# A change to a kernel

A Trainium2 kernel in raw Bass. Each change is traced through the code before it is run; then its result is given, and at the end why.

## The inputs

From the reference program:

~~~python
D_MODEL = 1024
BATCH = 1
SEQ = 256
DEPTH = 4
DEC_BATCH = 8
DEC_SEQ = 8
PAST_LEN = 1024
PAGE_SIZE = 128
N_MIXERS = 3
N_RWKV = (DEPTH + 2) // 3
N_MLA = (DEPTH + 1) // 3
N_MAMBA = DEPTH // 3
RW_HEAD = 64
RW_HEADS = D_MODEL // RW_HEAD
RW_DECAY_LORA = 64
RW_AAA_LORA = 64
RW_MV_LORA = 32
RW_GATE_LORA = 160
RW_LNX_EPS = 64e-5
MLA_HEADS = 16
MLA_Q_LORA = 512
MLA_KV_LORA = 256
MLA_NOPE = 64
MLA_ROPE = 32
MLA_V = 64
MLA_SCALE = 1.0 / math.sqrt(MLA_NOPE + MLA_ROPE)
ROPE_THETA = 10000.0
Q_BLOCK = 128
MB_INNER = 2 * D_MODEL
MB_HEAD = 64
MB_HEADS = MB_INNER // MB_HEAD
MB_GROUPS = 4
MB_STATE = 128
MB_CONV = 4
MB_CONV_DIM = MB_INNER + 2 * MB_GROUPS * MB_STATE
MB_IN_DIM = MB_INNER + MB_CONV_DIM + MB_HEADS
MB_CHUNK = 128
FFN_HIDDEN = 4 * D_MODEL
NORM_EPS = 1e-6
F32 = jnp.float32
kernel_name = 'hybrid_rwkv7_mla_mamba2_decode_step'
~~~

The reference program's inputs, by name, type and shape:

~~~text
x_prompt: float32 [1, 256, 1024]
x_sample: float32 [8, 8, 1024]
cache_mla_ckv: float32 [1, 80, 128, 256]
cache_mla_kpe: float32 [1, 80, 128, 32]
state_rwkv_wkv: float32 [2, 8, 16, 64, 64]
state_rwkv_shift: float32 [2, 8, 1024]
state_ssm: float32 [1, 8, 32, 64, 128]
state_conv: float32 [1, 8, 3, 3072]
page_table: int32 [8, 8]
norm_mix: float32 [4, 1024]
norm_ffn: float32 [4, 1024]
ffn_w1: float32 [4, 1024, 4096]
ffn_w2: float32 [4, 4096, 1024]
rwkv_mu: float32 [2, 6, 1024]
rwkv_w_rkv: float32 [2, 3, 1024, 1024]
rwkv_w0: float32 [2, 1024]
rwkv_w1: float32 [2, 1024, 64]
rwkv_w2: float32 [2, 64, 1024]
rwkv_a0: float32 [2, 1024]
rwkv_a1: float32 [2, 1024, 64]
rwkv_a2: float32 [2, 64, 1024]
rwkv_v0: float32 [1, 1024]
rwkv_v1: float32 [1, 1024, 32]
rwkv_v2: float32 [1, 32, 1024]
rwkv_g1: float32 [2, 1024, 160]
rwkv_g2: float32 [2, 160, 1024]
rwkv_k_k: float32 [2, 1024]
rwkv_k_a: float32 [2, 1024]
rwkv_r_k: float32 [2, 16, 64]
rwkv_lnx_w: float32 [2, 1024]
rwkv_lnx_b: float32 [2, 1024]
rwkv_w_o: float32 [2, 1024, 1024]
mla_w_in: float32 [1, 1024, 800]
mla_q_norm: float32 [1, 512]
mla_kv_norm: float32 [1, 256]
mla_w_uq: float32 [1, 512, 16, 96]
mla_w_uk: float32 [1, 256, 16, 64]
mla_w_uv: float32 [1, 256, 16, 64]
mla_qn_norm: float32 [1, 64]
mla_qr_norm: float32 [1, 32]
mla_kn_norm: float32 [1, 64]
mla_kr_norm: float32 [1, 32]
mla_w_o: float32 [1, 1024, 1024]
mamba_w_in: float32 [1, 1024, 5152]
mamba_conv_w: float32 [1, 4, 3072]
mamba_conv_b: float32 [1, 3072]
mamba_dt_bias: float32 [1, 32]
mamba_a_log: float32 [1, 32]
mamba_d: float32 [1, 32]
mamba_norm: float32 [1, 2048]
mamba_w_o: float32 [1, 2048, 1024]
~~~

## The kernel

This version passes the check below. Parts that the changes do not touch are left out, as marked.

~~~python
from contextlib import ExitStack
import numpy as np
import concourse.bass as bass
from concourse import mybir
from concourse.alu_op_type import AluOpType as ALU
F32 = mybir.dt.float32
F32R = mybir.dt.float32r
I32 = mybir.dt.int32
ACT = mybir.ActivationFunctionType
AX = mybir.AxisListType.X
P = 128
C = 1024
KT = C // P
TP, NB, TS = 256, 8, 8
T = TP + NB * TS
DEPTH = 4
PAST, PAGE, POOL = 1024, 128, 80
NPG = PAST // PAGE
# ... lines 19 to 24 left out
NEG = -1.0e30
RING = 3
SPLIT = 3
ARENA = 35400
W = KT * T
CONST_COLS = {}
def make_constants():
# ... lines 32 to 52 left out
    half = 16
# ... lines 54 to 84 left out
    add("eps", np.tile(np.float32([EPS, 64e-5, 64 * EPS]), (P, 1)))
# ... lines 86 to 123 left out
        self.sem, self.key, self.old, self.new, self.n = sem, key, old, new, 0
    def tick(self, *name, also=()):
        self.n += 1
        self.new[(self.key, name)] = self.n
        for other in also:
            self.new[(self.key, other)] = self.n
        return self.sem, 1
    def at(self, *name):
        if self.old is None:
            return self.sem, 1
        return self.sem, self.old[(self.key, name)]
class Kit:
    def __init__(self, nc, ctx, io, old):
        self.nc, self.ctx, self.io, self.old, self.new = nc, ctx, io, old, {}
# ... lines 138 to 151 left out
        self.ps = ctx.enter_context(nc.psum_tensor("banks", [P, 8, 512], F32))
# ... lines 153 to 156 left out
    def const(self, name, rows=slice(0, P)):
        c, n = CONST_COLS[name]
        return self.consts[rows, c:c + n]
    def eps(self, i, rows=slice(0, P)):
        return self.const("eps", rows)[:, i:i + 1]
# ... lines 162 to 168 left out
    def sem(self, name):
        self.stage += 1
        return self.ctx.enter_context(self.nc.semaphore(f"{name}{self.stage}"))
    def at(self, offset, *shape, rows=P):
        n = int(np.prod(shape))
        assert offset + n <= self.arena_size, (offset, shape)
        a = self.arena[0:rows, offset:offset + n]
        if len(shape) == 2:
            a = a.rearrange("p (a b) -> p a b", a=shape[0])
        elif len(shape) == 3:
            a = a.rearrange("p (a b c) -> p a b c", a=shape[0], b=shape[1])
        return a
    def rounded(self, offset, *shape):
        n = int(np.prod(shape))
        assert offset + n <= self.arena_size and offset % 8 == 0, (offset, shape)
        self.views += 1
        a = self.nc.alloc_sbuf_tensor_at(f"rounded{self.views}", [P, n], F32R, offset=self.arena_address + 4 * offset)[:, :]
        if len(shape) == 2:
            a = a.rearrange("p (a b) -> p a b", a=shape[0])
        elif len(shape) == 3:
            a = a.rearrange("p (a b c) -> p a b c", a=shape[0], b=shape[1])
        return a
# ... lines 191 to 207 left out
class Split:
    def __init__(self, k, parts, act_did, pe_did, vec_did):
        self.k, self.parts, self.act_did, self.pe_did, self.vec_did = k, parts, act_did, pe_did, vec_did
    def raw(self, i):
        p, half = self.parts[i]
        return self.k.ring[:, p % RING, 8 * half:8 * half + 8, :]
    def hi(self, act, i):
# ... lines 215 to 221 left out
    def lo(self, vec, i):
# ... lines 223 to 230 left out
    def product(self, out, i, t, x_hi, x_lo, start, stop):
        mm, k = self.k.nc.tensor.matmul, self.k
        hi, lo = k.w_hi[:, i % SPLIT, t, :], k.w_lo[:, i % SPLIT, t, :]
        mm(out, hi, x_hi, start=start, stop=False)
        mm(out, hi, x_lo, start=False, stop=False)
        return mm(out, lo, x_hi, start=False, stop=stop)
def round_act(k, act, act_did, vec_did, src, hi, n, name, step="xh"):
# ... lines 238 to 240 left out
def rest_vec(k, vec, act_did, vec_did, src, hi, lo, n, step="xl", of="xh"):
# ... lines 242 to 244 left out
def norm_act(k, act, act_did, pe_did, sq, rs, split=None):
# ... lines 246 to 249 left out
    k.nc.scalar.activation(rs, k.bank(7, T), ACT.Sqrt, bias=k.eps(0)).then_inc(*act_did.tick("root"))
# ... lines 251 to 253 left out
        ins = k.nc.tensor.matmul(k.bank(7, T), k.const("mean1024"), sq[:, i * T:(i + 1) * T], start=i == 0, stop=i == KT - 1)
# ... lines 255 to 262 left out
def stage_load(k):
    nc, io = k.nc, k.io
# ... lines 265 to 276 left out
def stage_ffn(k, l):
    nc = k.nc
    act_did, pe_did, vec_did = k.tallies("act", "pe", "vec")
# ... lines 280 to 284 left out
    sq = k.arena[:, 2 * W:3 * W]
# ... lines 286 to 391 left out
RW = dict(R=0, K=W, V=2 * W, LW=3 * W, A=4 * W, G=5 * W, SG=5 * W, DX=6 * W, XM=7 * W, LH=11 * W,
          AR=6 * W, BK=8 * W, TMP=10 * W)
def stage_rwkv_project(k, l, j):
    nc, io = k.nc, k.io
    act_did, pe_did, vec_did = k.tallies("act", "pe", "vec")
# ... lines 397 to 412 left out
    sq = k.arena[:, RW["G"]:RW["G"] + W]
# ... lines 414 to 426 left out
    with nc.Block() as block:
# ... lines 428 to 488 left out
        def _(pe):
            norm_pe(k, pe, act_did, pe_did, sq)
            for n, (what, m) in enumerate(plan):
# ... lines 492 to 503 left out
                if what in mix_of:
                    src = mixed if what == "hv" else raw_mix[mix_of[what]]
                    for i in range(KT):
                        if what != "hv":
                            pe.wait_ge(*vec_did.at("mix", mix_of[what], i))
                        if what == "hv":
                            if i == 0:
                                k.wait_panel(pe, lb)
                            o, lhs = out[32:64, :], k.tile(lb, i)[:, 32:64]
                        elif what == "hw":
                            if i == 0:
                                k.wait_panel(pe, la)
                            o, lhs = out[0:64, :], k.tile(la, i)[:, 0:64]
                        elif what == "ha":
                            o, lhs = out[64:128, :], k.tile(la, i)[:, 64:128]
                        elif what == "hg":
                            o, lhs = out, k.tile(la, 8 + i)
                        else:
                            o, lhs = out[0:32, :], k.tile(lb, i)[:, 0:32]
# ... lines 523 to 541 left out
        def _(act):
# ... lines 543 to 551 left out
            for n, (what, m) in enumerate(plan):
# ... lines 553 to 568 left out
                else:
                    bias = {"SG": "v0", "LW": "w0", "A": "a0"}[what]
# ... lines 571 to 575 left out
def stage_rwkv_prepare(k, j):
    nc = k.nc
    act_did, pe_did, vec_did, pool_did = k.tallies("act", "pe", "vec", "pool")
    R, K, V, LW, A = (k.arena[:, RW[n]:RW[n] + W] for n in ("R", "K", "V", "LW", "A"))
    T1, T2, T3 = (k.arena[:, RW["TMP"] + i * W:RW["TMP"] + (i + 1) * W] for i in range(3))
    T4 = k.normed[:, :]
    AR = k.at(RW["AR"], KT * NCK, P)
    BK = k.at(RW["BK"], KT * NCK, P)
# ... lines 584 to 624 left out
            v.tensor_tensor(T2, LW, K, ALU.mult).then_inc(*vec_did.tick("rk"))
# ... lines 626 to 630 left out
            nc.gpsimd.tensor_tensor(T4, T3, LW, ALU.subtract).then_inc(*pool_did.tick("before"))
# ... lines 632 to 656 left out
def stage_rwkv_scan(k, j):
    nc, io = k.nc, k.io
    act_did, pe_did, vec_did, pool_did = k.tallies("act", "pe", "vec", "pool")
# ... lines 660 to 662 left out
    AR = k.at(RW["AR"], KT * NCK, P)
    BK = k.at(RW["BK"], KT * NCK, P)
# ... lines 665 to 681 left out
    x0, S = (k.normed[:, 1024 + 512 * i:1536 + 512 * i].rearrange("p (a b) -> p a b", a=KT) for i in range(2))
    pc = k.at(k.arena_size - 96, KT, 12)
    bcols = [slice(CK, P), slice(0, CK)]
    half = [slice(0, 64), slice(64, 128)]
# ... lines 686 to 728 left out
                        ins = nc.tensor.transpose(k.ps[:, 4 * g, (f % 4) * P:(f % 4 + 1) * P], BK[:, f * NCK + c, :], k.const("ident"))
# ... lines 730 to 883 left out
                        v.tensor_tensor(TT[g], TT[g], b3(g, 2)[:, 0:4, :], ALU.add).then_inc(*vec_did.tick("T", c, g, lev))
# ... lines 885 to 906 left out
                        v.tensor_tensor(S[:, fs, :], S[:, fs, :], bc(pc[:, fs, c], CK), ALU.mult).then_inc(*vec_did.tick("S", c, g))
# ... lines 908 to 932 left out
def stage_rwkv_output(k, j):
    nc = k.nc
    act_did, pe_did, vec_did, pool_did = k.tallies("act", "pe", "vec", "pool")
    p0 = k.panel
    k.panel += 4
    Y, BON, G = (k.at(RW[n], KT, T) for n in ("K", "R", "G"))
    flat = lambda a: a.rearrange("p a b -> p (a b)")
    SQ, RS = k.at(RW["AR"], KT, T), k.at(RW["BK"], KT, T)
# ... lines 941 to 944 left out
    with nc.Block() as block:
# ... lines 946 to 960 left out
        def _(act):
# ... lines 962 to 966 left out
            nc.scalar.activation(RS, allbanks, ACT.Sqrt, bias=k.eps(1)).then_inc(*act_did.tick("root"))
# ... lines 968 to 970 left out
        def _(vec):
            v = nc.vector
            vec.wait_ge(*pe_did.at("mean"))
            v.tensor_tensor(Y, Y, allbanks, ALU.subtract).then_inc(*vec_did.tick("centred"))
            for i in range(SPLIT):
                split.lo(vec, i)
            vec.wait_ge(*act_did.at("root"))
            v.reciprocal(RS, RS).then_inc(*vec_did.tick("rs"))
# ... lines 979 to 992 left out
HEADS = 16
ML, _o = {}, 0
for _n, _s in (("WUK", 2048), ("WUKT", 2048), ("WUV", 2048), ("CN", 2 * T), ("KPE", T), ("QN", KT * T), ("QP", 4 * T),
               ("OT", KT * T), ("KN", KT * TP), ("VT", 2 * C), ("REST", 0)):
    ML[_n] = _o
# ... lines 998 to 1000 left out
def stage_mla_project(k, l):
    nc, io = k.nc, k.io
    act_did, pe_did, vec_did = k.tallies("act", "pe", "vec")
    landed = k.sem("mla_weights")
    stored = k.sem("mla_stored")
    p0 = k.panel
    k.panel += 7
    wuk, wuv = k.at(ML["WUK"], 2, C), k.at(ML["WUV"], 2, C)
    CN, KPE, QN, QP = k.at(ML["CN"], 2, T), k.at(ML["KPE"], T), k.at(ML["QN"], KT, T), k.at(ML["QP"], 4, T)
# ... lines 1010 to 1014 left out
    SQ = k.at(o + 7 * T, KT, T)
# ... lines 1016 to 1033 left out
    with nc.Block() as block:
        @block.sync
        def _(sp):
            sp.dma_start(flat(wuk), io["w_uk"]).then_inc(landed, 16)
            sp.dma_start(flat(k.at(ML["WUKT"], 8, 256)), io["w_ukT"]).then_inc(landed, 16)
            sp.dma_start(flat(wuv), io["w_uv"]).then_inc(landed, 16)
            k.load_panels(sp, vec_did, p0, 7)
            sp.wait_ge(*vec_did.at("cn", 1))
            sp.dma_start(io["ckv"], flat(CN)).then_inc(stored, 16)
            sp.wait_ge(*vec_did.at("kpe"))
            sp.dma_start(io["kpe"], KPE[0:32, :]).then_inc(stored, 16)
            sp.wait_ge(stored, 32)
        @block.tensor
        def _(pe):
# ... lines 1048 to 1050 left out
            for n, (what, m) in enumerate(kinds):
                if what == "qn" and m == 0:
# ... lines 1053 to 1057 left out
                    mm(k.bank(6, T), k.const("mean32"), SQ[:, 6, :], start=True, stop=True).then_inc(*pe_did.tick("lat"))
# ... lines 1059 to 1061 left out
                    pe.wait_ge(landed, 48)
# ... lines 1063 to 1073 left out
                elif what in ("qn", "qp"):
                    part = 7 + (n - 7) // 2
# ... lines 1076 to 1085 left out
                else:
                    t, half = m // 2, m % 2
# ... lines 1088 to 1108 left out
        def _(act):
# ... lines 1110 to 1112 left out
            for n, (what, m) in enumerate(kinds):
# ... lines 1114 to 1119 left out
                s.activation(dst, src, ACT.Copy).then_inc(*act_did.tick("t", n))
# ... lines 1121 to 1124 left out
                if what == "kp":
# ... lines 1126 to 1128 left out
                    s.activation(SQ[:, 6, :], KA, ACT.Square).then_inc(*act_did.tick("sqa"))
                    act.wait_ge(*pe_did.at("lat"))
                    act.wait_ge(*vec_did.at("x", KT - 1))
                    s.activation(r3, k.ps[:, 4:7, 0:T], ACT.Sqrt, bias=k.eps(0)).then_inc(*act_did.tick("rlat"))
                    round_act(k, act, act_did, vec_did, lambda i: QA[:, i, :], qh, 4, "qan", "qh")
            act.wait_ge(*act_did.at("t", len(kinds) - 1))
            s.activation(flat(SQ), flat(QN), ACT.Square).then_inc(*act_did.tick("sqn"))
            s.activation(flat(SP4), flat(QP), ACT.Square)
            s.activation(flat(SK), flat(KN), ACT.Square).then_inc(*act_did.tick("sqp"))
            act.wait_ge(*pe_did.at("qstat"))
            s.activation(RQ, k.ps[:, :, 0:T], ACT.Sqrt, bias=k.eps(0)).then_inc(*act_did.tick("rootq"))
# ... lines 1140 to 1144 left out
        def _(vec):
# ... lines 1146 to 1153 left out
            v.reciprocal(r3, r3).then_inc(*vec_did.tick("r3"))
# ... lines 1155 to 1160 left out
            for i in range(2):
                v.scalar_tensor_tensor(CN[:, i, :], CA[:, i, :], k.param("kv_norm", i), r3[:, 1, :], ALU.mult, ALU.mult)\
# ... lines 1163 to 1170 left out
            for i in range(7 + SPLIT, len(parts)):
                split.lo(vec, i)
            vec.wait_ge(*act_did.at("rootq"))
            v.reciprocal(RQ, RQ).then_inc(*vec_did.tick("rq"))
# ... lines 1175 to 1177 left out
            v.reciprocal(RP, RP).then_inc(*vec_did.tick("rp"))
            vec.wait_ge(*vec_did.at("rp"))
            v.scalar_tensor_tensor(QP, QP, k.param("qr"), RP, ALU.mult, ALU.mult).then_inc(*vec_did.tick("qpn"))
            v.reciprocal(RK, RK).then_inc(*vec_did.tick("rk"))
            vec.wait_ge(*vec_did.at("rk"))
# ... lines 1183 to 1189 left out
def stage_mla_prompt(k):
    nc = k.nc
    act_did, pe_did, vec_did, pool_did = k.tallies("act", "pe", "vec", "pool")
    KPE, QN, QP = k.at(ML["KPE"], T), k.at(ML["QN"], KT, T), k.at(ML["QP"], 4, T)
    KN, VT, OT = k.at(ML["KN"], KT, TP), k.at(ML["VT"], 2, C), k.at(ML["OT"], KT, T)
    o = ML["REST"]
    S = [k.at(o + 1024 * i, 4, 256) for i in range(2)]
# ... lines 1197 to 1200 left out
    def head(g, i):
        h = (g % 4) * 4 + (i % 2) * 2 + i // 2
        return h, h // 2, slice(64 * (h % 2), 64 * (h % 2) + 64)
    with nc.Block() as block:
        @block.tensor
        def _(pe):
            mm = nc.tensor.matmul
            def scores(g):
# ... lines 1209 to 1212 left out
                pe.wait_ge(*pool_did.at("qm", g))
# ... lines 1214 to 1219 left out
            def values(g):
# ... lines 1221 to 1224 left out
                for i in range(4):
                    for kt in range(qt + 1):
                        ins = nc.tensor.transpose(k.ps[:, 4 + i // 2, ((i % 2) * 2 + kt) * P:((i % 2) * 2 + kt + 1) * P],
                                                  S[g % 2][:, i, kt * P:(kt + 1) * P], k.const("ident"))
# ... lines 1229 to 1244 left out
        def _(pool):
            nc.gpsimd.memset(QM[0], 0.0)
            nc.gpsimd.memset(QM[1], 0.0).then_inc(*pool_did.tick("zero"))
            pool.wait_ge(*pool_did.at("zero"))
            for g in range(NG):
                if g >= 2:
                    pool.wait_ge(*pe_did.at("s", g - 2))
                for a in range(4):
                    rows = slice(32 * a, 32 * a + 32)
                    ins = nc.gpsimd.tensor_copy(QM[g % 2][rows, a, :], QP[rows, g % 4, (g // 4) * P:(g // 4 + 1) * P])
                ins.then_inc(*pool_did.tick("qm", g))
        @block.vector
        def _(vec):
            v = nc.vector
            for g in range(NG):
                qt = g // 4
                Sg = S[g % 2]
# ... lines 1262 to 1270 left out
                v.tensor_reduce(st[:, g, 0:4], Sg[:, :, 0:(qt + 1) * P], AX, ALU.max).then_inc(*vec_did.tick("m", g))
# ... lines 1272 to 1274 left out
                v.reciprocal(st[:, g, 12:16], st[:, g, 8:12]).then_inc(*vec_did.tick("rd", g))
# ... lines 1276 to 1279 left out
        def _(act):
            s = nc.scalar
            def exps(g):
                n = (g // 4 + 1) * P
                act.wait_ge(*vec_did.at("nm", g))
                for i in range(4):
                    s.activation(S[g % 2][:, i, 0:n], S[g % 2][:, i, 0:n], ACT.Exp, bias=st[:, g, 4 + i:5 + i], scale=MLA_SCALE,
                                 accum_out=st[:, g, 8 + i:9 + i]).then_inc(*act_did.tick("e", g, i))
            def out(g):
                act.wait_ge(*pe_did.at("pt", g))
                if g >= 2:
                    act.wait_ge(*pe_did.at("o", g - 2))
                for kt in range(g // 4 + 1):
                    ins = s.activation(PT[g % 2][:, kt::2, :],
                                       k.ps[:, 4:6, :].rearrange("p a b -> p (a b)").rearrange("p (a b) -> p a b", a=8)[:, kt::2, :],
                                       ACT.Copy)
                ins.then_inc(*act_did.tick("pt", g))
                act.wait_ge(*pe_did.at("o", g))
                f = (g % 4) * 2
                s.activation(OT[:, f:f + 2, (g // 4) * P:(g // 4 + 1) * P],
                             k.ps[:, 6 + g % 2, 0:256].rearrange("p (a b) -> p a b", a=2), ACT.Copy).then_inc(*act_did.tick("o", g))
            for g in range(NG + 1):
                if g < NG:
                    exps(g)
                if g:
                    out(g - 1)
def stage_mla_sample(k):
# ... lines 1307 to 1312 stand in the diff
    pages = k.at(o, 16, 640)
    o += 16 * 640
    SQ = [k.at(o + 1024 * i, HEADS, 64) for i in range(2)]
    o += 2048
    QL = k.at(o, 2, NB, P)
    o += 2048
    QX = k.at(o, NB, P)
    o += 1024
    OL = k.at(ML_OL, 2, HEADS, 64)
# ... lines 1322 to 1327 stand in the diff
        @block.sync
        def _(sp):
            for b in range(NB):
                if b >= 2:
                    sp.wait_ge(*pe_did.at("pv", b - 2))
# ... lines 1333 to 1344 stand in the diff
            for rc in range(2):
                for h, f, r in HEAD_ROWS:
# ... lines 1347 to 1358 stand in the diff
                else:
# ... lines 1360 to 1372 stand in the diff
                mm(sc[:, P:2 * P], kp, QX[:, b, :], start=True, stop=True).then_inc(*pe_did.tick("s", n))
            def turn(b):
                pe.wait_ge(*vec_did.at("mx", b))
# ... lines 1376 to 1383 stand in the diff
                ins.then_inc(*pe_did.tick("cn", b))
            def spread(b):
                pe.wait_ge(*vec_did.at("diag", b))
                mm(k.ps[:, 6, P:2 * P], k.const("ones"), diag[:, 0:P], start=True, stop=True).then_inc(*pe_did.tick("mb", b))
            def values(b):
                pe.wait_ge(*act_did.at("e", b))
# ... lines 1390 to 1413 stand in the diff
            s = nc.scalar
            act.wait_ge(*pe_did.at("ql"))
            for rc in range(2):
                for par in range(2):
# ... lines 1418 to 1447 stand in the diff
                            .then_inc(*act_did.tick("e", b - 1))
        @block.vector
        def _(vec):
            v = nc.vector
            vec.wait_ge(*pool_did.at("zero"))
            for a in range(4):
                rows = slice(32 * a, 32 * a + 32)
# ... lines 1455 to 1472 stand in the diff
                        d = S[b % 2][0:m, kt, :]
                        v.scalar_tensor_tensor(d.rearrange("p (h q) -> p h q", h=HEADS),
                                               k.ps[0:m, 4 + n % 2, 0:P].rearrange("p (h q) -> p h q", h=HEADS), 8.0,
                                               bc(rk, TS), ALU.mult, ALU.mult).then_inc(*vec_did.tick("s0", n))
                        vec.wait_ge(*vec_did.at("s0", n))
                        v.tensor_tensor(d, d, k.ps[0:m, 4 + n % 2, P:2 * P], ALU.add).then_inc(*vec_did.tick("s", n))
                        if kt == 8:
                            vec.wait_ge(*vec_did.at("s", n))
                            dh = d.rearrange("p (h q) -> p h q", h=HEADS)
                            v.tensor_tensor(dh, dh, bcm(k.const("new8", slice(0, TS)), HEADS), ALU.add).then_inc(*vec_did.tick("new", b))
# ... lines 1483 to 1498 stand in the diff
                        for rc in range(2):
                            ins = v.tensor_tensor(OL[:, rc, :, (b - 1) * TS:b * TS],
                                                  k.ps[:, 7, rc * P:(rc + 1) * P].rearrange("p (h q) -> p h q", h=HEADS),
                                                  rden[:, 0:P].rearrange("p (h q) -> p h q", h=HEADS), ALU.mult)
# ... lines 1503 to 1509 stand in the diff
    p0 = k.panel
    k.panel += 4
    wuv, OL, OT = k.at(ML["WUV"], 2, C), k.at(ML_OL, 2, HEADS, 64), k.at(ML["OT"], KT, T)
    oh, ol = k.rounded(ML["KN"], KT, T), k.rounded(ML["KN"] + W, KT, T)
    split = out_split(k, p0, KT, act_did, pe_did, vec_did)
    with nc.Block() as block:
        @block.sync
        def _(sp):
            k.load_panels(sp, vec_did, p0, 4)
        @block.tensor
        def _(pe):
            for h, f, r in HEAD_ROWS:
                for rc in range(2):
                    ins = nc.tensor.matmul(k.ps[r, 7, f * 64:(f + 1) * 64], wuv[:, rc, h * 64:(h + 1) * 64], OL[:, rc, h, :],
                                           start=rc == 0, stop=rc == 1)
            ins.then_inc(*pe_did.tick("uv"))
            out_project_pe(k, pe, split, oh, ol, KT, lambda e, i: e.wait_ge(*vec_did.at("xl", i)))
        @block.scalar
        def _(act):
            act.wait_ge(*pe_did.at("uv"))
            nc.scalar.activation(OT[:, :, TP:T], k.ps[:, 7, :].rearrange("p (a b) -> p a b", a=KT), ACT.Copy)\
                .then_inc(*act_did.tick("uv"))
            split.hi(act, 0)
            act.wait_ge(*act_did.at("uv"))
            for i in range(KT):
                nc.scalar.activation(oh[:, i, :], OT[:, i, :], ACT.Copy).then_inc(*act_did.tick("xh", i))
            for i in range(1, SPLIT):
                split.hi(act, i)
            out_project_act(act, split)
        @block.vector
        def _(vec):
            split.lo(vec, 0)
            rest_vec(k, vec, act_did, vec_did, lambda i: OT[:, i, :], oh, ol, KT)
            for i in range(1, SPLIT):
                split.lo(vec, i)
            out_project_vec(k, vec, split, KT)
MH = 32
MT = 16
# ... lines 1548 to 1552 left out
def stage_mamba_project(k, l):
    nc, io = k.nc, k.io
    act_did, pe_did, vec_did, pool_did = k.tallies("act", "pe", "vec", "pool")
    landed = k.sem("conv_in")
    stored = k.sem("conv_stored")
    p0 = k.panel
    k.panel += 21
    XBC, ZS, DT = k.at(MB["XBC"], 24, T), k.at(MB["ZS"], MT, T), k.at(MB["DT"], T)
# ... lines 1561 to 1571 left out
    SQ = k.at(o, KT * T)
# ... lines 1573 to 1579 left out
    xh, xl = k.rounded(MB["Y"], KT, T), k.rounded(MB["Y"] + W, KT, T)
    split = Split(k, [(p0 + n // 2, n % 2) for n in range(ntile)], act_did, pe_did, vec_did)
    xt = lambda i: x[:, i * T:(i + 1) * T]
    with nc.Block() as block:
        @block.sync
        def _(sp):
            sp.dma_start(cin.rearrange("p a b -> p (a b)"), io["conv_in"]).then_inc(landed, 16)
            k.load_panels(sp, vec_did, p0, 21)
        @block.tensor
        def _(pe):
            norm_pe(k, pe, act_did, pe_did, SQ)
            for n in range(ntile):
# ... lines 1592 to 1598 left out
                ins.then_inc(*pe_did.tick("part", n))
        @block.scalar
        def _(act):
            s = nc.scalar
            norm_act(k, act, act_did, pe_did, SQ, rs, split)
            round_act(k, act, act_did, vec_did, xt, xh, KT, "x")
            for n in range(ntile):
                act.wait_ge(*pe_did.at("part", n))
# ... lines 1607 to 1609 left out
                elif n < 40:
                    i = n - 16
                    if i >= NS:
                        act.wait_ge(*vec_did.at("conv", i - NS))
                        act.wait_ge(*pool_did.at("out", i - NS))
                        act.wait_ge(*act_did.at("xbc", i - NS))
                    s.activation(acc[i % NS], b, ACT.Identity, scale=k.param("conv_w", 3 * 24 + i))
                    s.activation(rawp(i)[:, 3:TP + 3], b[:, 0:TP], ACT.Copy)
                    s.activation(raws(i)[:, :, 3:11], b[:, TP:T].rearrange("p (b t) -> p b t", b=NB), ACT.Copy)\
                        .then_inc(*act_did.tick("t", n))
                else:
                    s.activation(DT[0:MH, :], b[0:MH, :], ACT.Identity, bias=k.param("dt_bias")[0:MH, :]).then_inc(*act_did.tick("t", n))
                if n >= 17:
                    i = n - 17
                    act.wait_ge(*vec_did.at("conv", i))
                    s.activation(XBC[:, i, :], acc[i % NS], ACT.Silu, bias=k.param("conv_b", i)).then_inc(*act_did.tick("xbc", i))
                split.hi(act, n + SPLIT)
        @block.gpsimd
        def _(pool):
            for i in range(NS):
                nc.gpsimd.memset(raw[i][:, 0:3], 0.0).then_inc(*pool_did.tick("zero", i))
            for i in range(24):
                pool.wait_ge(*act_did.at("t", 16 + i))
                nc.gpsimd.tensor_copy(cout[:, i, 0:3], rawp(i)[:, TP:TP + 3])
                nc.gpsimd.tensor_copy(cout[:, i, 3:27].rearrange("p (b t) -> p b t", b=NB), raws(i)[:, :, 8:11])\
                    .then_inc(*pool_did.tick("out", i))
            pool.wait_ge(*pool_did.at("out", 23))
            nc.gpsimd.dma_start(io["conv_out"], cout.rearrange("p a b -> p (a b)")).then_inc(stored, 16)
            pool.wait_ge(stored, 16)
        @block.vector
        def _(vec):
            v = nc.vector
            for i in range(SPLIT):
                split.lo(vec, i)
            norm_vec(k, vec, act_did, vec_did, rs, f"norm_mix{l}")
            rest_vec(k, vec, act_did, vec_did, xt, xh, xl, KT)
            for n in range(16):
                split.lo(vec, n + SPLIT)
            vec.wait_ge(landed, 16)
            vec.wait_ge(*pool_did.at("zero", NS - 1))
            for i in range(24):
# ... lines 1651 to 1655 left out
                for j in range(3):
# ... lines 1657 to 1660 left out
                    v.scalar_tensor_tensor(accs(i), raws(i)[:, :, j:j + TS], w, accs(i), ALU.mult, ALU.add)\
                        .then_inc(*vec_did.tick("tap", i, j, also=[("conv", i)] if j == 2 else []))
                split.lo(vec, 16 + i + SPLIT)
def stage_mamba_decay(k):
    nc = k.nc
    act_did, pe_did, vec_did = k.tallies("act", "pe", "vec")
# ... lines 1667 to 1673 left out
    with nc.Block() as block:
        @block.scalar
        def _(act):
# ... lines 1677 to 1682 left out
            s.activation(t1, t2, ACT.Ln, bias=1.0).then_inc(*act_did.tick("ln"))
# ... lines 1684 to 1689 left out
            for f in range(MT):
                act.wait_ge(*pe_did.at("eab", f))
                s.activation(EAB[:, f, :], k.bank(f % 4, T), ACT.Copy).then_inc(*act_did.tick("eab", f))
        @block.vector
        def _(vec):
# ... lines 1695 to 1700 left out
            v.tensor_tensor_scan(AC, k.const("reset_m", slice(0, MH)), t2, 0.0, ALU.mult, ALU.add).then_inc(*vec_did.tick("ac"))
            vec.wait_ge(*vec_did.at("ac"))
            v.tensor_copy(ends[:, 0:2], AC[:, P - 1:TP:P])
            v.tensor_copy(ends[:, 2:10], AC[:, TP + TS - 1::TS]).then_inc(*vec_did.tick("ends"))
            vec.wait_ge(*vec_did.at("ends"))
            v.tensor_tensor(dg, bcm(k.const("ident", slice(0, MH))[:, 0:MH], 10), bc(ends, MH), ALU.mult).then_inc(*vec_did.tick("dg"))
            v.tensor_tensor(TE[:, 0:TP].rearrange("p (a b) -> p a b", a=2), bc(ends[:, 0:2], P),
                            AC[:, 0:TP].rearrange("p (a b) -> p a b", a=2), ALU.subtract)
            v.tensor_tensor(TE[:, TP:T].rearrange("p (a b) -> p a b", a=NB), bc(ends[:, 2:10], TS),
                            AC[:, TP:T].rearrange("p (a b) -> p a b", a=NB), ALU.subtract).then_inc(*vec_did.tick("te"))
# ... lines 1711 to 1735 left out
def stage_mamba_scan(k):
    nc, io = k.nc, k.io
    act_did, pe_did, vec_did, pool_did = k.tallies("act", "pe", "vec", "pool")
    state_in = [k.sem("ssm_in_a"), k.sem("ssm_in_b")]
    state_out = [k.sem("ssm_out_a"), k.sem("ssm_out_b")]
    prompt_out = k.sem("ssm_prompt_out")
    XBC, Y, AC = k.at(MB["XBC"], 24, T), k.at(MB["Y"], MT, T), k.at(MB["AC"], T, rows=MH)
# ... lines 1743 to 1754 left out
    with nc.Block() as block:
        @block.sync
        def _(sp):
            for b in range(2):
                sp.dma_start(flat(HB[b]), io["ssm"][b]).then_inc(state_in[b], 16)
            sp.wait_ge(*vec_did.at("HT", 1))
            sp.dma_start(io["ssm_prompt"], flat(HT)).then_inc(prompt_out, 16)
            for b in range(NB):
                sp.wait_ge(*vec_did.at("HB", b))
                sp.dma_start(io["ssm_sample"][b], flat(HB[b % 2])).then_inc(state_out[b % 2], 16)
                if b + 2 < NB:
                    sp.wait_ge(state_out[b % 2], 16 * (b // 2 + 1))
                    sp.dma_start(flat(HB[b % 2]), io["ssm"][b + 2]).then_inc(state_in[b % 2], 16)
# ... lines 1768 to 1771 left out
        def _(pe):
            mm = nc.tensor.matmul
            for c in range(3):
# ... lines 1775 to 1781 left out
                    ins = nc.tensor.transpose(k.ps[0:n, f // 4, (f % 4) * P:(f % 4 + 1) * P], XBC[:, f, tok], k.const("ident"))
                ins.then_inc(*pe_did.tick("xt", c))
                for g in range(4):
                    ins = nc.tensor.transpose(k.ps[0:n, 4, g * P:(g + 1) * P], XBC[:, 16 + g, tok], k.const("ident"))
# ... lines 1786 to 1797 left out
                def outputs(q):
# ... lines 1799 to 1807 left out
                    pe.wait_ge(*pool_did.at("m", c, q))
# ... lines 1809 to 1818 left out
                if c < 2:
                    pe.wait_ge(*pool_did.at("xdw", c))
# ... lines 1821 to 1825 left out
            pe.wait_ge(*pool_did.at("xdw", 2))
# ... lines 1827 to 1829 left out
            for b in range(NB):
                cols = slice(TP + TS * b, TP + TS * b + TS)
# ... lines 1832 to 1843 left out
        def _(act):
            s = nc.scalar
            for c in range(3):
                _, n = span[c]
                act.wait_ge(*pe_did.at("bt", c))
                s.activation(flat(BT)[0:n, :], k.bank(4)[0:n, :], ACT.Copy).then_inc(*act_did.tick("bt", c))
# ... lines 1850 to 1933 left out
def stage_mamba_output(k):
    nc = k.nc
    act_did, pe_did, vec_did = k.tallies("act", "pe", "vec")
# ... lines 1937 to 1939 left out
    SQ, RS = k.at(MB["XBC"], MT, T), k.at(MB["REST"], 4, T)
# ... lines 1941 to 1974 left out
                nc.scalar.activation(RS[:, g, :], k.bank(4 + g, T), ACT.Sqrt, bias=k.eps(0)).then_inc(*act_did.tick("root", g))
# ... lines 1976 to 2002 left out
def build(nc, old):
    io = {}
    for name, shape in INPUTS.items():
        io[name] = nc.dram_tensor(f"in_{name}", list(shape), I32 if name == "page_table" else F32, kind="ExternalInput").ap()
    for name, shape in OUTPUTS.items():
        io[name] = nc.dram_tensor(f"out_{name}", list(shape), F32, kind="ExternalOutput").ap()
# ... lines 2009 to 2114 left out
def kernel(**inputs):
# ... lines 2116 to 2125 left out
    rows = lambda w: w.reshape(2, P, C).transpose(1, 0, 2).reshape(P, 2 * C)
    a = {
# ... lines 2128 to 2136 left out
        "pages": np.concatenate([ck, ckT, np.tile(kp.transpose(0, 2, 1), (1, 4, 1))], 2),
# ... lines 2138 to 2152 left out
    ss = r["ssm_sample"].reshape(NB, P, MH, 64).transpose(0, 2, 3, 1)
# ... lines 2154 to 2159 left out
~~~

## The check

Each version is built for the chip and then run in the instruction-level simulator with its race detector on. The run must end, and the outputs must be finite and agree with the reference within bounds. A version can fail by a data race, a semaphore race, a deadlock, NaN or inf, wrong values, a read of memory that it has not written, or a refusal by the build. The simulator fills memory that was never written with NaN and refuses most reads of bytes that still belong to an earlier tile.

## Change 1, to the kernel above

~~~diff
--- before.py
+++ after.py
@@ -1307,6 +1307,7 @@
     nc, io = k.nc, k.io
     act_did, pe_did, vec_did, pool_did = k.tallies("act", "pe", "vec", "pool")
     landed = [k.sem("pages_a"), k.sem("pages_b")]
+    landed_first = [k.sem("first_pages_a"), k.sem("first_pages_b")]
     wuk, wukT = k.at(ML["WUK"], 2, C), k.at(ML["WUKT"], KT, 256)
     CN, KPE, QN, QP = k.at(ML["CN"], 2, T), k.at(ML["KPE"], T), k.at(ML["QN"], KT, T), k.at(ML["QP"], 4, T)
     o = ML["KN"]
@@ -1322,6 +1323,16 @@
     o = ML_SMALL
     mx, diag, rden, cnew_a, cnew_b, ss = (k.at(o + 256 * i, 256) for i in range(6))
     m1 = ss[:, 128:129]
+    esum, rk_new = diag[:, P:2 * P], rden[0:TS, P:2 * P]
+    ss_all, rk_all = ss[0:64, 64:80], ss[0:64, 80:96]
+    wuk_hi, wuk_lo = k.rounded(o + 6 * 256, 2, C), k.rounded(ML["WUK"], 2, C)
+    ct_hi = [k.rounded(ML["WUKT"] + 512 * i, 256) for i in range(3)]
+    ct_lo = [k.rounded(ML["WUKT"] + 512 * i + 256, 256) for i in range(3)]
+    last_tile = NB * NPG - 1
+    def page_ahead(b, kt):
+        if kt < 6:
+            return [b * NPG + kt + 2]
+        return [(b + 1) * NPG + kt - 7] if kt > 6 and b + 1 < NB else []
     cnew = [cnew_a, cnew_b]
     S = [k.normed[:, 1152 * i:1152 * (i + 1)].rearrange("p (a b) -> p a b", a=9) for i in range(2)]
     with nc.Block() as block:
@@ -1333,12 +1344,14 @@
                 for kt in range(NPG):
                     page = sp.value_load(k.table[0:1, b * NPG + kt:b * NPG + kt + 1], min_val=0, max_val=POOL - 1)
                     sp.dma_start(pages[:, (b % 2) * NPG + kt, :],
-                                 io["pages"][bass.ds(page, 1), :, :].rearrange("a p n -> (a p) n")).then_inc(landed[b % 2], 16)
+                                 io["pages"][bass.ds(page, 1), :, :].rearrange("a p n -> (a p) n")).then_inc((landed_first if kt < 2 else landed)[b % 2], 16)
         @block.gpsimd
         def _(pool):
             nc.gpsimd.memset(QX, 0.0).then_inc(*pool_did.tick("zero"))
-            for i in range(2):
-                nc.gpsimd.memset(S[i][:, 8, :], NEG).then_inc(*pool_did.tick("neg", i))
+            for b in range(NB):
+                if b >= 2:
+                    pool.wait_ge(*pe_did.at("pv", b - 2))
+                nc.gpsimd.memset(S[b % 2][:, 8, :], NEG).then_inc(*pool_did.tick("neg", b))
         @block.tensor
         def _(pe):
             mm = nc.tensor.matmul
@@ -1347,12 +1360,23 @@
                     ins = mm(k.ps[:, 2 * rc + h % 2, f * 64:(f + 1) * 64], wukT[r, f, rc * P:(rc + 1) * P],
                              QN[r, f, TP:T], start=True, stop=True)
             ins.then_inc(*pe_did.tick("ql"))
+            for half in range(2):
+                for rc in range(2):
+                    ins = mm(k.ps[0:64, 4 + half, :], CN[:, rc, TP:T], wuk[:, rc, half * 512:half * 512 + 512],
+                             start=rc == 0, stop=rc == 1)
+            ins.then_inc(*pe_did.tick("kraw_new"))
+            pe.wait_ge(*vec_did.at("rk_all"))
+            for b in range(NB):
+                ins = mm(k.ps[0:TS, 6, 16 * b:16 * b + 16], k.const("ident")[0:64, TS * b:TS * b + TS], rk_all, start=True, stop=True)
+            ins.then_inc(*pe_did.tick("rk_new"))
             pe.wait_ge(*act_did.at("ql"))
             pe.wait_ge(*vec_did.at("qx"))
             def tile(b, kt):
                 n = b * 9 + kt
                 if kt == 0:
-                    pe.wait_ge(landed[b % 2], 16 * NPG * (b // 2 + 1))
+                    pe.wait_ge(landed_first[b % 2], 32 * (b // 2 + 1))
+                if kt == 2:
+                    pe.wait_ge(landed[b % 2], 16 * (NPG - 2) * (b // 2 + 1))
                 if kt < NPG:
                     pg = pages[:, (b % 2) * NPG + kt, :]
                     ct, kp, m = [pg[:, 256:384], pg[:, 384:512]], pg[:, 512:640], P
@@ -1360,13 +1384,20 @@
                     cs = slice(TP + TS * b, TP + TS * b + TS)
                     ct, kp, m = [CN[:, 0, cs], CN[:, 1, cs]], KPE[:, cs], TS
                 if n >= 2:
-                    pe.wait_ge(*act_did.at("sq", n - 2))
                     pe.wait_ge(*vec_did.at("s", n - 2))
-                for half in range(2):
-                    for rc in range(2):
-                        ins = mm(k.ps[0:m, 2 * (n % 2) + half, :], ct[rc], wuk[:, rc, half * 512:half * 512 + 512],
-                                 start=rc == 0, stop=rc == 1)
-                ins.then_inc(*pe_did.tick("kraw", n))
+                if kt < NPG:
+                    q = b * NPG + kt
+                    if q >= 2:
+                        pe.wait_ge(*act_did.at("sq", q - 2))
+                    pe.wait_ge(*vec_did.at("ct_lo", q))
+                    for half in range(2):
+                        out, cols = k.ps[:, 2 * (q % 2) + half, :], slice(half * 512, half * 512 + 512)
+                        for rc in range(2):
+                            hi, lo = (c[q % 3][:, rc * P:(rc + 1) * P] for c in (ct_hi, ct_lo))
+                            mm(out, hi, wuk_hi[:, rc, cols], start=rc == 0, stop=False)
+                            mm(out, hi, wuk_lo[:, rc, cols], start=False, stop=False)
+                            ins = mm(out, lo, wuk_hi[:, rc, cols], start=False, stop=rc == 1)
+                    ins.then_inc(*pe_did.tick("kraw", q))
                 sc = k.ps[0:m, 4 + n % 2, :]
                 for rc in range(2):
                     mm(sc[:, 0:P], ct[rc], QL[:, rc, b, :], start=rc == 0, stop=rc == 1)
@@ -1376,8 +1407,7 @@
                 pe.wait_ge(*act_did.at("cn", b))
                 nc.tensor.transpose(k.ps[:, 6, 0:P], mx[:, 0:P], k.const("ident")).then_inc(*pe_did.tick("mt", b))
             def turn_new(b):
-                if b:
-                    pe.wait_ge(*vec_did.at("sub", b - 1))
+                pe.wait_ge(*(vec_did.at("sub", b - 1) if b else vec_did.at("rk_new")))
                 for rc in range(2):
                     ins = nc.tensor.transpose(k.ps[0:TS, 6, 256 + P * rc:256 + P * rc + P],
                                               CN[:, rc, TP + TS * b:TP + TS * b + TS], k.const("ident"))
@@ -1390,24 +1420,25 @@
                 if b:
                     pe.wait_ge(*vec_did.at("ol", b - 1))
                 s = S[b % 2]
-                for part in range(3):
+                for part in range(2):
                     for kt in range(9):
                         rows = slice(0, P if kt < 8 else TS)
-                        lhs = k.const("ones") if part == 2 else \
-                            pages[:, (b % 2) * NPG + kt, part * P:(part + 1) * P] if kt < 8 else cnew[b % 2][:, part * P:(part + 1) * P]
-                        ins = mm(k.ps[:, 7, part * P:(part + 1) * P], lhs[rows, :], s[rows, kt, :], start=kt == 0, stop=kt == 8)
-                ins.then_inc(*pe_did.tick("pv", b))
+                        lhs = pages[:, (b % 2) * NPG + kt, part * P:(part + 1) * P] if kt < 8 else \
+                            cnew[b % 2][:, part * P:(part + 1) * P]
+                        mm(k.ps[:, 7, part * P:(part + 1) * P], lhs[rows, :], s[rows, kt, :], start=kt == 0, stop=kt == 8)
+                pe.wait_ge(*vec_did.at("esum", b))
+                mm(k.ps[:, 7, 2 * P:3 * P], k.const("ones"), esum, start=True, stop=True).then_inc(*pe_did.tick("pv", b))
             for b in range(NB + 1):
                 for kt in range(9):
                     if b < NB:
                         tile(b, kt)
                     if b < NB and kt == 5:
                         turn_new(b)
-                    if b and kt == 1:
+                    if b and kt == 0:
                         turn(b - 1)
-                    if b and kt == 3:
+                    if b and kt == 2:
                         spread(b - 1)
-                    if b and kt == 6:
+                    if b and kt == 4:
                         values(b - 1)
         @block.scalar
         def _(act):
@@ -1418,30 +1449,51 @@
                     ins = s.activation(QL[:, rc, :, :].rearrange("p b (h q) -> p h b q", h=HEADS)[:, par::2, :, :],
                                        k.ps[:, 2 * rc + par, :].rearrange("p (f b q) -> p f b q", f=KT, b=NB), ACT.Copy)
             ins.then_inc(*act_did.tick("ql"))
-            def root(n):
-                m = P if n % 9 < NPG else TS
-                act.wait_ge(*vec_did.at("ss", n))
-                s.activation(ss[0:m, 32 + 16 * (n % 2):48 + 16 * (n % 2)], ss[0:m, 16 * (n % 2):16 * (n % 2) + 16], ACT.Sqrt,
-                             bias=k.eps(2, slice(0, m))).then_inc(*act_did.tick("root", n))
+            act.wait_ge(*pe_did.at("kraw_new"))
+            s.activation(SQ[0][0:64, :, :].rearrange("p a b -> p (a b)"), k.ps[0:64, 4:6, :].rearrange("p a b -> p (a b)"), ACT.Square)\
+                .then_inc(*act_did.tick("sq_new"))
+            s.activation(wuk_hi, wuk, ACT.Copy).then_inc(*act_did.tick("wuk_hi"))
+            def round_page(q):
+                if q > last_tile:
+                    return
+                b, kt = q // NPG, q % NPG
+                if kt == 0:
+                    act.wait_ge(landed_first[b % 2], 32 * (b // 2 + 1))
+                if kt == 2:
+                    act.wait_ge(landed[b % 2], 16 * (NPG - 2) * (b // 2 + 1))
+                if q >= 3:
+                    act.wait_ge(*pe_did.at("kraw", q - 3))
+                s.activation(ct_hi[q % 3], pages[:, (b % 2) * NPG + kt, 256:512], ACT.Copy).then_inc(*act_did.tick("ct_hi", q))
+            round_page(0)
+            act.wait_ge(*vec_did.at("ss_new"))
+            s.activation(rk_all, ss_all, ACT.Sqrt, bias=k.eps(2, slice(0, 64))).then_inc(*act_did.tick("root_new"))
+            round_page(1)
+            def root(q):
+                act.wait_ge(*vec_did.at("ss", q))
+                s.activation(ss[:, 32 + 16 * (q % 2):48 + 16 * (q % 2)], ss[:, 16 * (q % 2):16 * (q % 2) + 16], ACT.Sqrt,
+                             bias=k.eps(2)).then_inc(*act_did.tick("root", q))
             for b in range(NB + 1):
                 for kt in range(9):
-                    if b == NB and kt == 0:
-                        root(NB * 9 - 1)
-                    if b < NB:
-                        n = b * 9 + kt
-                        m = P if kt < NPG else TS
-                        if n:
-                            root(n - 1)
-                        act.wait_ge(*pe_did.at("kraw", n))
-                        if n >= 2:
-                            act.wait_ge(*vec_did.at("ss", n - 2))
-                        s.activation(SQ[n % 2][0:m, :, :].rearrange("p a b -> p (a b)"),
-                                     k.ps[0:m, 2 * (n % 2):2 * (n % 2) + 2, :].rearrange("p a b -> p (a b)"), ACT.Square)\
-                            .then_inc(*act_did.tick("sq", n))
+                    if b < NB and kt < NPG:
+                        q = b * NPG + kt
+                        if kt:
+                            root(q - 1)
+                        for ahead in page_ahead(b, kt):
+                            round_page(ahead)
+                        act.wait_ge(*pe_did.at("kraw", q))
+                        if q >= 2:
+                            act.wait_ge(*vec_did.at("ss", q - 2))
+                        s.activation(SQ[q % 2].rearrange("p a b -> p (a b)"),
+                                     k.ps[:, 2 * (q % 2):2 * (q % 2) + 2, :].rearrange("p a b -> p (a b)"), ACT.Square)\
+                            .then_inc(*act_did.tick("sq", q))
+                    elif b < NB:
+                        root(b * NPG + NPG - 1)
+                        for ahead in page_ahead(b, kt):
+                            round_page(ahead)
                     if b < NB and kt == 6:
                         act.wait_ge(*pe_did.at("cn", b))
                         s.activation(cnew[b % 2][0:TS, :], k.ps[0:TS, 6, 256:512], ACT.Copy).then_inc(*act_did.tick("cn", b))
-                    if b and kt == 4:
+                    if b and kt == 3:
                         act.wait_ge(*vec_did.at("sub", b - 1))
                         sb = S[(b - 1) % 2]
                         s.activation(sb.rearrange("p a b -> p (a b)"), sb.rearrange("p a b -> p (a b)"), ACT.Exp, scale=MLA_SCALE)\
@@ -1455,18 +1507,40 @@
                 ins = v.tensor_copy(QX[rows, :, :].rearrange("p b (g a q) -> p g a b q", g=4, a=4)[:, :, a, :, :],
                                     QP[rows, :, TP:T].rearrange("p g (b q) -> p g b q", b=NB))
             ins.then_inc(*vec_did.tick("qx"))
-            vec.wait_ge(*pool_did.at("neg", 1))
+            vec.wait_ge(*act_did.at("sq_new"))
+            v.tensor_reduce(ss_all, SQ[0][0:64, :, :], AX, ALU.add).then_inc(*vec_did.tick("ss_new"))
+            vec.wait_ge(*act_did.at("wuk_hi"))
+            v.tensor_tensor(wuk_lo, wuk, wuk_hi.bitcast(F32), ALU.subtract).then_inc(*vec_did.tick("wuk_lo"))
+            def rest_page(q):
+                if q <= last_tile:
+                    vec.wait_ge(*act_did.at("ct_hi", q))
+                    v.tensor_tensor(ct_lo[q % 3], pages[:, (q // NPG % 2) * NPG + q % NPG, 256:512], ct_hi[q % 3].bitcast(F32),
+                                    ALU.subtract).then_inc(*vec_did.tick("ct_lo", q))
+            rest_page(0)
+            vec.wait_ge(*act_did.at("root_new"))
+            v.reciprocal(rk_all, rk_all).then_inc(*vec_did.tick("rk_all"))
+            rest_page(1)
+            vec.wait_ge(*pe_did.at("rk_new"))
+            v.tensor_copy(rk_new, k.ps[0:TS, 6, 0:P]).then_inc(*vec_did.tick("rk_new"))
             for b in range(NB + 1):
                 for kt in range(9):
                     if b < NB:
                         n = b * 9 + kt
                         m = P if kt < NPG else TS
-                        s1, rk = ss[0:m, 16 * (n % 2):16 * (n % 2) + 16], ss[0:m, 32 + 16 * (n % 2):48 + 16 * (n % 2)]
-                        vec.wait_ge(*act_did.at("sq", n))
-                        v.tensor_reduce(s1, SQ[n % 2][0:m, :, :], AX, ALU.add).then_inc(*vec_did.tick("ss", n))
-                        vec.wait_ge(*act_did.at("root", n))
-                        v.reciprocal(rk, rk).then_inc(*vec_did.tick("rk", n))
-                        vec.wait_ge(*vec_did.at("rk", n))
+                        for ahead in page_ahead(b, kt):
+                            rest_page(ahead)
+                        if kt < NPG:
+                            q = b * NPG + kt
+                            s1, rk = ss[:, 16 * (q % 2):16 * (q % 2) + 16], ss[:, 32 + 16 * (q % 2):48 + 16 * (q % 2)]
+                            vec.wait_ge(*act_did.at("sq", q))
+                            v.tensor_reduce(s1, SQ[q % 2], AX, ALU.add).then_inc(*vec_did.tick("ss", q))
+                            vec.wait_ge(*act_did.at("root", q))
+                            v.reciprocal(rk, rk).then_inc(*vec_did.tick("rk", q))
+                            vec.wait_ge(*vec_did.at("rk", q))
+                        else:
+                            rk = rk_new[:, 16 * b:16 * b + 16]
+                            vec.wait_ge(*vec_did.at("rk_new"))
+                            vec.wait_ge(*pool_did.at("neg", b))
                         vec.wait_ge(*pe_did.at("s", n))
                         if kt == 0 and b >= 2:
                             vec.wait_ge(*pe_did.at("pv", b - 2))
@@ -1483,16 +1557,19 @@
                             vec.wait_ge(*vec_did.at("new", b))
                             v.tensor_reduce(mx[:, 0:P], S[b % 2].rearrange("p k c -> p c k"), AX, ALU.max)\
                                 .then_inc(*vec_did.tick("mx", b))
-                    if b and kt == 1:
+                    if b and kt == 0:
                         vec.wait_ge(*pe_did.at("mt", b - 1))
                         v.tensor_reduce(m1[:, 0:1], k.ps[:, 6, 0:P], AX, ALU.max).then_inc(*vec_did.tick("m1", b - 1))
                         vec.wait_ge(*vec_did.at("m1", b - 1))
                         v.tensor_scalar(diag[:, 0:P], k.const("ident"), m1[:, 0:1], None, ALU.mult).then_inc(*vec_did.tick("diag", b - 1))
-                    if b and kt == 3:
+                    if b and kt == 2:
                         vec.wait_ge(*pe_did.at("mb", b - 1))
                         sb = S[(b - 1) % 2]
                         v.tensor_tensor(sb, sb, bcm(k.ps[:, 6, P:2 * P], 9), ALU.subtract).then_inc(*vec_did.tick("sub", b - 1))
-                    if b and kt == 7:
+                    if b and kt == 3:
+                        vec.wait_ge(*act_did.at("e", b - 1))
+                        v.tensor_reduce(esum, S[(b - 1) % 2].rearrange("p k c -> p c k"), AX, ALU.add).then_inc(*vec_did.tick("esum", b - 1))
+                    if b and kt == 5:
                         vec.wait_ge(*pe_did.at("pv", b - 1))
                         v.reciprocal(rden[:, 0:P], k.ps[:, 7, 256:384]).then_inc(*vec_did.tick("rd", b - 1))
                         vec.wait_ge(*vec_did.at("rd", b - 1))
@@ -1503,7 +1580,7 @@
                         ins.then_inc(*vec_did.tick("ol", b - 1))
 ML_OL = ML["KN"] + 16 * 640 + 2048 + 2048 + 1024
 ML_SMALL = ML_OL + 2048
-assert ML_SMALL + 6 * 256 <= ARENA, ML_SMALL
+assert ML_SMALL + 6 * 256 + 2048 <= ARENA, ML_SMALL
 def stage_mla_output(k):
     nc = k.nc
     act_did, pe_did, vec_did = k.tallies("act", "pe", "vec")
~~~

### Trace

1. Hunks in order.
   - `landed_first`: two new DMA semaphores.
   - Views: `esum` in `diag[:, 128:256]`, `rk_new` in `rden[0:8, 128:256]`, `ss_all`/`rk_all` in `ss` columns 64:96, `wuk_hi` after `ss`, `wuk_lo` over WUK, three `ct_hi`/`ct_lo` pairs over WUKT; `page_ahead`.
   - Sync: pages 0 and 1 of a batch signal `landed_first`, the other six `landed`.
   - Pool: the NEG memset runs once per batch.
   - PE: `kraw_new` in banks 4,5; `rk_new` in bank 6; `kraw` in banks 0-3 by page index q from rounded pairs; part 2 of `values` becomes one matmul over `esum`; turn, spread and values move to kt 0, 2, 4.
   - Act: `sq_new`, `wuk_hi`, `round_page`, root by q, exp at kt 3.
   - Vector: `ss_new`, `wuk_lo`, `rest_page`, `rk_all`, `rk_new`, `esum`; consumers at kt 0, 2, 3, 5.
   - The space assert grows by 2048.

2. Space. T=320, so CN=6144, KPE=6784, QN=7104, QP=9664, OT=10944, KN=13504. ML_OL = 13504+10240+2048+2048+1024 = 28864 and ML_SMALL = 30912. `wuk_hi` spans 32448 to 34496, below 35400, and 32448 is a multiple of 8. `ss` ends at 32448, so nothing overlaps. The ct pairs take 2048 to 3584, inside WUKT (2048 to 4096) and clear of WUV at 4096. In `ss`, columns 0:64, 64:96 and 128 are disjoint.

3. Does `wuk_lo` destroy `wuk` before a reader finishes? The plain `wuk` is read by `kraw_new`, by the `wuk_hi` activation and by the subtraction. Act waits on `kraw_new` before `wuk_hi`; Vector waits on `wuk_hi`. The subtraction is in place with identical addresses. The Trainium skill warns about 2-port modes for shifted overlaps, but says `tensor_tensor` has no such mode. `tile` no longer reads `wuk`, and `stage_mla_output` reads only `wuv`.

4. Does `ct_hi[0]` overwrite `wukT` under the `ql` matmuls? `round_page(0)` follows act's `kraw_new` wait, and `kraw_new` is behind `ql` on PE, where matmuls complete in program order.

5. Which pages get rounded? q=0 and 1 come before the loop. For b=0, kt 0..5 give q 2..7, kt 6 gives none, kt 7 and 8 give 8 and 9. At b=7, kt 0..5 give 58..63 and kt 7, 8 give none. Each of the 64 pages appears once, in the same order on act and Vector.

6. Slot reuse modulo 3. `round_page(3)` waits on `kraw` 0. PE's `kraw` 0 waited on `ct_lo` 0, so Vector's read of `ct_hi[0]` is also over. `rest_page(3)` waits on `ct_hi` 3 and inherits the order. PE's `ct_lo` wait also covers the earlier `wuk_lo` tick and, through Vector, `wuk_hi`.

7. DMA counts. `landed_first[b % 2]` gains 32 per batch, and the wait is 32*(b//2+1). `landed` gains 96, and the wait is 16*6*(b//2+1). For b=2 that is 64 and 192. Could batch 2's increments fill act's wait for batch 0? Those loads are issued after `pv` 0, whose PE predecessors `kraw` 0..7 needed act's `ct_hi` 0..7. The same edge stops a page being replaced while act or Vector reads it.

8. Startup order. PE: `ql`, `kraw_new`, then waits `rk_all`. Act: `ql`, `sq_new`, `wuk_hi`, `ct_hi` 0, waits `ss_new`, `root_new`, `ct_hi` 1. Vector: `qx`, `ss_new`, `wuk_lo`, `ct_lo` 0, waits `root_new`, `rk_all`, `ct_lo` 1, waits PE `rk_new`. PE's eight small matmuls need only `rk_all`, so the chain closes without a cycle.

9. Steady state, b=1.
   - kt 0, q=8: act rounds q=10 after `kraw` 7, then takes `kraw` 8. Vector subtracts q=10, waits `sq` 8, then `root` 8, which act issues at kt 1 after `ss` 8. That act trip first needs only `ss` 8. PE issues `turn(0)` after tile 9, with `mx` 0 and `cn` 0 already made; Vector then meets `mt` 0.
   - kt 2: PE `spread(0)` has `diag` from Vector kt 0; Vector makes `sub` 0.
   - kt 3: act's exp waits `sub` 0. Vector waits `root` 11, issued by act at kt 4 behind that exp; `sub` 0 is already out, so no cycle. Then `esum` 0 follows `e` 0.
   - kt 4: PE `values(0)` finds `e` and `esum`. Vector meets `pv` 0 at kt 5.
   - kt 7: act rounds q=16, needing loads for b=2, released by `pv` 0 at kt 4. This closes too.
   - kt 8: act does root 15, which Vector's kt 7 awaits.
   - b=8: no page work; exp at kt 3, values at kt 4, output at kt 5. The removed `root(NB * 9 - 1)` is replaced by root 63 at b=7, kt 8.

10. PSUM. Banks 0-3 by q: PE waits `sq` q-2; the initial QL reads are covered by `act_did.at("ql")`. Banks 4,5: the first score write follows `rk_all`, which follows act's `sq_new` read; later ones wait `s` n-2. Does q drifting from n matter? The two sets of banks are separate. Bank 6: Vector copies `rk_new`, and `turn_new(0)` waits for exactly that; later `sub`, `cn` and `diag` waits separate PE from each reader. Bank 7: `values(b)` waits `ol` b-1.

11. Accumulation flags. In a `kraw` bank only the first hi×hi of rc 0 starts. The eight bank-6 matmuls each start and stop on their own columns, as does the final `esum` matmul after both parts stopped, so cleared bits harm nothing.

12. Denominator. The old third part summed only 8 rows of tile 8; `esum` adds all 128. Are rows 8..127 zero after exp? Pool rewrites NEG for every b after `pv` b-2, and Vector waits `neg` b before writing rows 0:8. NEG minus the maximum gives exp of about -1e29, which is 0. Pool's memset cannot hit an unfinished read: `pv` b-2 waited on `esum` and `e`. A single initial memset would have left zeros in the next maximum; this version does not.

13. Row norms of new tokens. Row 8b+t of `CN[:, :, TP:T]` maps through `ident[0:64, 8b:8b+8]` to partition t, columns 16b:16b+16, which is how `rk_new[:, 16 * b:...]` is read. eps(2) with the factor 8.0 matches the page path. The hi/lo product drops only lo×lo.

14. Reuse of small buffers. `SQ[0]` is rewritten after act's `ss_new` wait. `ss` slots by q%2 follow `root` q-2, and act's root q waits `ss` q, issued after `s0` of q-2. `esum` b is rewritten at trip b+1, after `pv` b-1 was awaited. `cnew[b % 2]` is rewritten behind PE `cn` b, later than `pv` b-2.

15. Operand legality. The rounded operands are written in the rounded dtype by act and Vector, and both sides of each product are F32R. Vector two-input operations start at partition 0. Pool touches only SBUF. The helper bodies `hi`/`lo` are left out, so builder acceptance of `bitcast(F32)` on a rounded view is unseen, though nothing printed contradicts it.

16. Weighing. No step yields a fault. The riskiest access is `wuk_lo` written over `wuk`, closed by `vec.wait_ge(*act_did.at("wuk_hi"))` behind act's `kraw_new` wait; next is the whole-tile `esum`, closed by the per-batch `neg` wait. The forecast is a pass.

Verdict before the run: it passes the check (chance of passing: 88 in 100).

### Result

The version passed the check.

## Why change 1 passed

A near version deadlocked:

~~~text
DeadlockException: Deadlock detected!
simulate(): machine quiescent with 16 timeline(s) still parked — deadlock:
  Core 0: ACT waits for SP, SP waits for PE, PE waits for DVE, DVE waits for ACT.
  Core 0: ACT is stuck at I-10738 (EventSemaphore, just before kernel.py:1457): pages_a16 (Sem139) is 128 and must be >= 256. SP I-8467 (DMACopy, kernel.py:1341) would add 16, but comes 4 instructions after I-8455, where SP is stuck; 23 more instructions would add to it.
  Core 0: SP is stuck at I-8455 (TensorLoad, kernel.py:1340): pe15 (Sem136) is 38 and must be >= 39. PE I-9500 (Matmu
~~~

From that version to this one (the hunks that bear on the fault; 3 others are left out):

~~~diff
--- before.py
+++ after.py
@@ -1329,4 +1330,8 @@
     ct_lo = [k.rounded(ML["WUKT"] + 512 * i + 256, 256) for i in range(3)]
     last_tile = NB * NPG - 1
+    def page_ahead(b, kt):
+        if kt < 6:
+            return [b * NPG + kt + 2]
+        return [(b + 1) * NPG + kt - 7] if kt > 6 and b + 1 < NB else []
     cnew = [cnew_a, cnew_b]
     S = [k.normed[:, 1152 * i:1152 * (i + 1)].rearrange("p (a b) -> p a b", a=9) for i in range(2)]
@@ -1428,9 +1435,9 @@
                     if b < NB and kt == 5:
                         turn_new(b)
-                    if b and kt == 1:
+                    if b and kt == 0:
                         turn(b - 1)
-                    if b and kt == 3:
+                    if b and kt == 2:
                         spread(b - 1)
-                    if b and kt == 6:
+                    if b and kt == 4:
                         values(b - 1)
         @block.scalar
@@ -1452,5 +1459,7 @@
                 b, kt = q // NPG, q % NPG
                 if kt == 0:
-                    act.wait_ge(landed[b % 2], 16 * NPG * (b // 2 + 1))
+                    act.wait_ge(landed_first[b % 2], 32 * (b // 2 + 1))
+                if kt == 2:
+                    act.wait_ge(landed[b % 2], 16 * (NPG - 2) * (b // 2 + 1))
                 if q >= 3:
                     act.wait_ge(*pe_did.at("kraw", q - 3))
@@ -1468,7 +1477,8 @@
                     if b < NB and kt < NPG:
                         q = b * NPG + kt
-                        round_page(q + 2)
                         if kt:
                             root(q - 1)
+                        for ahead in page_ahead(b, kt):
+                            round_page(ahead)
                         act.wait_ge(*pe_did.at("kraw", q))
                         if q >= 2:
@@ -1479,8 +1489,10 @@
                     elif b < NB:
                         root(b * NPG + NPG - 1)
+                        for ahead in page_ahead(b, kt):
+                            round_page(ahead)
                     if b < NB and kt == 6:
                         act.wait_ge(*pe_did.at("cn", b))
                         s.activation(cnew[b % 2][0:TS, :], k.ps[0:TS, 6, 256:512], ACT.Copy).then_inc(*act_did.tick("cn", b))
-                    if b and kt == 4:
+                    if b and kt == 3:
                         act.wait_ge(*vec_did.at("sub", b - 1))
                         sb = S[(b - 1) % 2]
@@ -1516,7 +1528,8 @@
                         n = b * 9 + kt
                         m = P if kt < NPG else TS
+                        for ahead in page_ahead(b, kt):
+                            rest_page(ahead)
                         if kt < NPG:
                             q = b * NPG + kt
-                            rest_page(q + 2)
                             s1, rk = ss[:, 16 * (q % 2):16 * (q % 2) + 16], ss[:, 32 + 16 * (q % 2):48 + 16 * (q % 2)]
                             vec.wait_ge(*act_did.at("sq", q))
@@ -1545,17 +1558,17 @@
                             v.tensor_reduce(mx[:, 0:P], S[b % 2].rearrange("p k c -> p c k"), AX, ALU.max)\
                                 .then_inc(*vec_did.tick("mx", b))
-                    if b and kt == 1:
+                    if b and kt == 0:
                         vec.wait_ge(*pe_did.at("mt", b - 1))
                         v.tensor_reduce(m1[:, 0:1], k.ps[:, 6, 0:P], AX, ALU.max).then_inc(*vec_did.tick("m1", b - 1))
                         vec.wait_ge(*vec_did.at("m1", b - 1))
                         v.tensor_scalar(diag[:, 0:P], k.const("ident"), m1[:, 0:1], None, ALU.mult).then_inc(*vec_did.tick("diag", b - 1))
-                    if b and kt == 3:
+                    if b and kt == 2:
                         vec.wait_ge(*pe_did.at("mb", b - 1))
                         sb = S[(b - 1) % 2]
                         v.tensor_tensor(sb, sb, bcm(k.ps[:, 6, P:2 * P], 9), ALU.subtract).then_inc(*vec_did.tick("sub", b - 1))
-                    if b and kt == 5:
+                    if b and kt == 3:
                         vec.wait_ge(*act_did.at("e", b - 1))
                         v.tensor_reduce(esum, S[(b - 1) % 2].rearrange("p k c -> p c k"), AX, ALU.add).then_inc(*vec_did.tick("esum", b - 1))
-                    if b and kt == 7:
+                    if b and kt == 5:
                         vec.wait_ge(*pe_did.at("pv", b - 1))
                         v.reciprocal(rden[:, 0:P], k.ps[:, 7, 256:384]).then_inc(*vec_did.tick("rd", b - 1))
~~~

The weakest place is the look-ahead, during trip b, into batch b+1's pages. Their slots are refilled only after `pv` b-1, while in the near version act must still issue a root that leads to that `pv`.

In the near version act ran `round_page(q + 2)` before `root(q - 1)`. At b=1, kt=6 that is page 16. Act waited for `pages_a` 256 with 128 present, that is batch 0's eight pages. SP waits for pe 39 with 38 done. Counting PE ticks (3 at startup, 17 tile ticks for b=0, `cn` 0, 14 tile ticks through tile(1,6), `mt`, `mb`, `cn` 1) gives 38, so number 39 is `pv` 0. `values(0)` at kt 6 likely waits for `esum` 0, which Vector placed at kt 5 behind `root` 13. Act would have issued `root` 13 right after the blocked wait. The message names the ring of engines but not the Vector instruction.

In the passing version `if kt: root(q - 1)` precedes the rounding, and `return [(b + 1) * NPG + kt - 7] if kt > 6 and b + 1 < NB else []` moves page 16 to kt 7. `esum` 0 sits at kt 3 and `values(0)` at kt 4, so `pv` 0 needs nothing behind act's wait. The rule comes from the code's in-order waits; the message confirms the ring. Which of these moves alone would suffice: not run.

On a chip. No chip run of this version is shown, and a pass in the simulator leaves that open.

The trace in hindsight. The forecast was right. Step 9 decided it: act "rounds q=16, needing loads for b=2, released by `pv` 0 at kt 4", with the exp at kt 3 and `root` 11 at kt 4 free of that wait. Steps 5 and 7 supply the page order and counts (64 pages once each; 64 and 192 for b=2), which recount correctly. Step 16 ranked the `wuk_lo` overwrite as riskiest, although the near run shows the slot-refill ring was the closest danger. Step 15 left builder acceptance of `bitcast(F32)` open, with the helper bodies left out; the pass settles that for this build only.

To carry over. When a look-ahead load or rounding is placed ahead of other work in an engine's in-order stream, find the first trip where it needs a refilled slot, and check that everything releasing that slot is issued before the wait on every engine in the chain.
